# A change to a kernel

A Trainium2 kernel in raw Bass. Each change is traced through the code before it is run; then its result is given, and at the end why.

## The inputs

From the reference program:

~~~python
D_MODEL = 2048
BATCH = 1
SEQ = 256
DEPTH = 1
DEC_BATCH = 1
DEC_SEQ = 64
PAST_LEN = 256
CHUNK = 64
N_HEADS = 8
QK_NOPE = 128
ROPE_DIM = 64
V_DIM = 128
Q_LORA = 512
KV_LORA = 512
ATTN_W = N_HEADS * V_DIM
CONV_CH = D_MODEL - ATTN_W
D_MIX = ATTN_W + CONV_CH
CONV_W = 3
D_IN = Q_LORA + KV_LORA + ROPE_DIM + 3 * CONV_CH
IN_SPLITS = (Q_LORA, Q_LORA + KV_LORA, Q_LORA + KV_LORA + ROPE_DIM,
             Q_LORA + KV_LORA + ROPE_DIM + CONV_CH, Q_LORA + KV_LORA + ROPE_DIM + 2 * CONV_CH)
N_GROUPS = 4
EXPERTS_PER_GROUP = 8
N_EXPERTS = N_GROUPS * EXPERTS_PER_GROUP
TOP_K = 2
D_FF_EXPERT = 512
MOE_BLOCK = 128
QBLK = 128
ROPE_THETA = 10000.0
EPS = 1e-6
ATTN_SCALE = (QK_NOPE + ROPE_DIM) ** -0.5
kernel_name = 'hymba_mla_shortconv_hiermoe_stream_step'
~~~

The reference program's inputs, by name, type and shape:

~~~text
x_prompt: float32 [1, 256, 2048]
x_sample: float32 [1, 64, 2048]
cache_kv_latent: float32 [1, 1, 256, 512]
cache_k_rope: float32 [1, 1, 256, 64]
state_conv: float32 [1, 1, 2, 1024]
norm_mix: float32 [1, 2048]
w_in: float32 [1, 2048, 4160]
norm_q: float32 [1, 512]
w_uq: float32 [1, 512, 1536]
norm_kv: float32 [1, 512]
w_uk: float32 [1, 512, 8, 128]
w_uv: float32 [1, 512, 8, 128]
conv_w: float32 [1, 3, 1024]
norm_attn_out: float32 [1, 1024]
norm_conv_out: float32 [1, 1024]
w_o: float32 [1, 2048, 2048]
norm_ffn: float32 [1, 2048]
w_router_group: float32 [1, 2048, 4]
b_router_group: float32 [1, 4]
w_router_expert: float32 [1, 2048, 4, 8]
b_router_expert: float32 [1, 4, 8]
w_gate: float32 [1, 32, 2048, 512]
w_up: float32 [1, 32, 2048, 512]
w_down: float32 [1, 32, 512, 2048]
norm_final: float32 [2048]
~~~

## The kernel

This version passes the check below. Parts that the changes do not touch are left out, as marked.

~~~python
from contextlib import ExitStack
import concourse.bass as bass
from concourse import mybir
F32 = mybir.dt.float32
F32R = mybir.dt.float32r
I32 = mybir.dt.int32
U32 = mybir.dt.uint32
ALU = mybir.AluOpType
ACT = mybir.ActivationFunctionType
AX = mybir.AxisListType.X
P = 128
D = 2048
SEQ, DEC, PAST = 256, 64, 256
T = SEQ + DEC
TILES = ((0, 128), (128, 128), (256, 64))
CHUNK = 64
H = 8
NOPE, ROPE, VD = 128, 64, 128
QKD = NOPE + ROPE
QL, KL = 512, 512
CH = 1024
NCH = CH // P
KC = D // P
LC = QL // P
KEYS = T + PAST
G, EPG = 4, 8
NE = G * EPG
FF = 512
B = 32
MAXB = -(-T // B)
EPS = 1e-6
SCALE = float(QKD) ** -0.5
SLOTS = 6
SLOT = 4096
RB = 6
SSQ_BANK, ACC_BANK = 6, 7
COMB_BANKS = (5, 6, 7, 1, 4, 2, 0, 3)
NEG = -3.0e38
C_ID, C_ROT, C_TRI, C_DUP, C_DROT = 0, 128, 256, 384, 512
C_FOLD, C_THR, C_IOTA, C_COS = 640, 704, 704 + MAXB, 704 + MAXB + P
C_SIN = C_COS + T
C_ALL = C_SIN + T
P_MIX, P_Q, P_KV, P_CONV, P_AO, P_CO, P_ST, P_FFN = 0, 16, 20, 24, 48, 56, 64, 80
P_ALL = 96
W_CQ, W_KV, W_KR, W_CONV, W_UV, W_PAIR, W_O = 0, 2, 4, 5, 17, 18, 22
W_END = 30
SPLIT_SLOTS = 4
def slot_of_item(n):
    return n % SPLIT_SLOTS if n < W_UV else (n - W_UV + 1) % (SPLIT_SLOTS - 1)
def projections():
    p = [(f"cq{m}", W_CQ + m // 2, P * (m % 2), P) for m in range(LC)]
    p += [(f"ckv{m}", W_KV + m // 2, P * (m % 2), P) for m in range(LC)]
    p += [("kr", W_KR, 0, ROPE)]
    for j in range(NCH // 2):
        p += [(f"{name}{2 * j + i}", W_CONV + 3 * j + k, P * i, P) for k, name in enumerate("ChB") for i in range(2)]
    return p
KT = ((0, 128), (128, 128), (256, 128), (384, 128), (512, 64))
# ... lines 58 to 70 left out
    def pair_jobs(p):
        return ([(f"qr{p}", "act")] + [(f"q{2 * p + i}", "act") for i in range(2)]
                + [(f"K{2 * p}_0", "dve"), (f"qrot{p}", "dve"), (f"K{2 * p}_1", "dve")]
                + [(f"K{2 * p + 1}_{s}", "dve") for s in range(2)])
# ... lines 75 to 87 left out
def trunk_layer_kernel(nc: bass.Bass, a):
# ... lines 89 to 91 left out
    for name, engine in jobs:
# ... lines 93 to 95 left out
    with ExitStack() as ctx:
        def sb(name, shape, dt=F32):
            return ctx.enter_context(nc.sbuf_tensor(name, shape, dt))
        def sem(name):
            return ctx.enter_context(nc.semaphore(name))
# ... lines 101 to 123 left out
        ps = ctx.enter_context(nc.psum_tensor("ps", [P, 8, 512], F32))
# ... lines 125 to 140 left out
        UE = T + 4
# ... lines 142 to 204 left out
        gain_last = r2[:, 2 * D:3 * D]
        xg = cq[:, :, :].rearrange("p c t -> p (c t)")[:, b_end:b_end + 512].rearrange("p (c j s) -> p c j s", c=4, j=4)
        gsb = work[:, 0:512]
        hsb = [b[:, :].rearrange("p (c q) -> p c q", c=4) for b in (work[:, 512:1024], const[:, C_COS:C_COS + 512])]
        yb = krt[:, 0:512]
        gT = const[:, C_ROT:C_ROT + T]
        gsbx = yx = work[:, w0 - 960:w0 - 448]
        gTx = work[:, w0 - 448:w0 - 128]
        hTx = work[:, w0 - 128:w0].rearrange("p (c s) -> p c s", c=4)
        sil = work[:, w0:w0 + 128].rearrange("p (c s) -> p c s", c=4)
        hT = work[:, w0 + 128:w0 + 256].rearrange("p (c s) -> p c s", c=4)
        xx = work[:, 4294:4806].rearrange("p (c j s) -> p c j s", c=4, j=4)
        assert w0 + 256 <= 2560 and b_end + 512 <= LC * T
        eq, eqg, eqx = (work[:, 2560 + 192 * k:2752 + 192 * k].rearrange("p (i k s) -> p i k s", i=3, k=2) for k in range(3))
        pick, pickr, pickx, pickrx = (work[:, 3136 + 96 * k:3232 + 96 * k].rearrange("p (i s) -> p i s", i=3) for k in range(4))
        gpick, gpickx = (work[:, 3520 + 384 * k:3904 + 384 * k].rearrange("p (i s) -> p i s", i=3) for k in range(2))
        placeg = work[:, 4288:4294].rearrange("p (i k) -> p i k", i=3)
# ... lines 222 to 246 left out
        gates_ready, x_gates = sem("gates_ready"), sem("x_gates")
        pick_ready, gathered, g_copied, transposed = sem("pick_ready"), sem("gathered"), sem("g_copied"), sem("transposed")
        xg_ready, weights_used, h_copied, folded = sem("xg_ready"), sem("weights_used"), sem("h_copied"), sem("folded")
        silu_ready, hT_ready, y_copied = sem("silu_ready"), sem("hT_ready"), sem("y_copied")
        gt_full, gt_copied, comb_full, comb_added = sem("gt_full"), sem("gt_copied"), sem("comb_full"), sem("comb_added")
        x_pick, x_gathered, x_copied, x_transposed = sem("x_pick"), sem("x_gathered"), sem("x_copied"), sem("x_transposed")
        x_ready, x_hcopied, x_folded = sem("x_ready"), sem("x_hcopied"), sem("x_folded")
        x_silu, x_hT, x_ycopied, extra_used = sem("x_silu"), sem("x_hT"), sem("x_ycopied"), [sem(f"extra_used{s}") for s in range(3)]
        x_gtfull, x_gtcopied, x_full, x_added = sem("x_gtfull"), sem("x_gtcopied"), sem("x_full"), sem("x_added")
# ... lines 256 to 265 left out
        def bank(name):
            return ps[:, job_index[name] % RB, :]
        def full(name):
            return job_index[name] + 1
        def claim(pe, name):
            n = job_index[name] - RB
            if n >= 0:
                before, engine = jobs[n]
                pe.wait_ge(drained[engine], drain_count[before])
            return bank(name)
        def slot_count(n):
            return 32 * sum(1 for k in range(n + 1) if slot_of_item(k) == slot_of_item(n))
        def expert_count(s):
            return 16 + 32 * sum(1 for k in range(W_END) if slot_of_item(k) == s)
        def wslot(n):
            return ring[:, slot_of_item(n), :]
        def w_raw(u, half):
            _, n, col, width = splits[u]
            w = wslot(n)[:, 0:KC * (256 if width == P else width)].rearrange("p (c n) -> p c n", c=KC)
            return w[:, 8 * half:8 * half + 8, col:col + width]
        def o_raw(v):
            w = wslot(W_O + v // 4).rearrange("p (c n) -> p c n", c=8)
            return w[:, 2 * (v % 4):2 * (v % 4) + 2, :]
        def wait_pair_used(engine, v):
            if v % 8 == 7:
                engine.wait_ge(psum_full, full(f"wo{v // 8}_1"))
            else:
                engine.wait_ge(o_used, v + 1 - v // 8)
        def phase1_weights():
            def cols(n, first, count, last):
                v = wslot(n)[:, 0:KC * count].rearrange("p (c n) -> p c n", c=KC)
                return n, [(v[:, k:k + 8, :], w_in[:, k:k + 8, first:first + count]) for k in (0, 8)], last
            for m in range(2):
                yield cols(W_CQ + m, 256 * m, 256, f"cq{2 * m + 1}")
# ... lines 300 to 303 left out
            for j in range(NCH // 2):
                for k, (first, job) in enumerate(((base + CH, "C"), (base + 2 * CH, "h"), (base, "B"))):
                    yield cols(W_CONV + 3 * j + k, first + 256 * j, 256, f"{job}{2 * j + 1}")
            v = wslot(W_UV).rearrange("p (c n) -> p c n", c=LC)
            yield W_UV, [(v[:, k:k + 2, :], w_uv[:, k:k + 2, :]) for k in (0, 2)], "V4_1"
# ... lines 309 to 323 left out
        def rows_of(m, w):
            return w.rearrange("(p c) n -> p (c n)", c=KC if m < 2 else 4)
# ... lines 326 to 345 left out
        def wait_slot_free(sp, last):
            if last in split_index:
                sp.wait_ge(w_lo_ready, 2 * split_index[last] + 2)
            elif last.startswith("half"):
                sp.wait_ge(wo_half_used, int(last[4:]) + 1)
            else:
                sp.wait_ge(psum_full, full(last))
        block = ctx.enter_context(nc.Block())
        @block.sync
        def _(sp):
# ... lines 356 to 359 left out
            for n, parts, _ in w1:
                if item_before[n] is not None:
                    wait_slot_free(sp, used_by[item_before[n]])
                for dst, src in parts:
# ... lines 364 to 373 left out
            def expert_rows(name, m, e):
                return rows_of(m, a[name][0, bass.ds(e, 1)].rearrange("a b c -> (a b) c"))
            def up_down_next(e, dst, signal):
                used = sp.value_load(tables[0:1, 3, bass.ds(e, 1)], min_val=1, max_val=65)
                sp.wait_ge(weights_used, e * 3 - 1)
                sp.wait_ge(extra_used[1], used)
                sp.dma_start(ring[:, 2:4, :].rearrange("p s n -> p (s n)"), expert_rows("w_up", 1, e)).then_inc(slot_full[2], 16)
                sp.wait_ge(weights_used, e * 3)
                sp.wait_ge(extra_used[2], used)
                sp.dma_start(ring[:, 4:6, :].rearrange("p s n -> p (s n)"), expert_rows("w_down", 2, e)).then_inc(slot_full[4], 16)
                sp.wait_ge(extra_used[0], used)
                sp.dma_start(dst, expert_rows("w_gate", 0, e + 1)).then_inc(signal, 16)
# ... lines 386 to 389 left out
            used = sp.value_load(tables[0:1, 3, NE - 1:NE], min_val=1, max_val=65)
            sp.wait_ge(weights_used, NE * 3 - 4)
            sp.wait_ge(extra_used[1], used)
            sp.dma_start(ring[:, 2:4, :].rearrange("p s n -> p (s n)"), rows_of(1, a["w_up"][0, NE - 1])).then_inc(slot_full[2], 16)
            sp.wait_ge(weights_used, NE * 3 - 3)
            sp.wait_ge(extra_used[2], used)
            for c in range(4):
# ... lines 397 to 431 left out
            def running_sum(acc, count, ready, summed):
                for c in range(count):
                    ready(c)
                    src = sq[:, c % 2, :]
                    if c:
                        pool.wait_ge(summed, c)
                        ins = pool.tensor_tensor(acc, acc, src, ALU.add)
                    else:
                        ins = pool.tensor_copy(acc, src)
                    ins.then_inc(summed, 1)
# ... lines 442 to 452 left out
        def _(pe):
            def wait_weights(n):
                pe.wait_ge(slot_full[slot_of_item(n)], slot_count(n))
# ... lines 456 to 483 left out
            def sum_squares(summed, count, src, bank):
                pe.wait_ge(summed, count)
                pe.matmul(ps[:, bank, 0:T], ones[:, :], src, start=True, stop=True).then_inc(ssq_full, 1)
# ... lines 487 to 569 left out
                def score(out, t0, tn, k0, kn):
                    pe.matmul(out, q[:, i, t0:t0 + tn], k[:, i, k0:k0 + kn], start=True, stop=False)
                    return pe.matmul(out, q[64 * i:64 * i + 64, 2, t0:t0 + tn], krt[64 * i:64 * i + 64, k0:k0 + kn], start=False, stop=True)
# ... lines 573 to 577 left out
            def probabilities_T(h):
                pe.wait_ge(p_ready, h + 1)
                b, pr = claim(pe, f"PT{h}a"), pb[h % 2]
                for k in range(3):
                    last = pe.transpose(b[:, P * k:P * (k + 1)], pr[:, P * k:P * (k + 1)], ident)
                last.then_inc(psum_full, 1)
                b = claim(pe, f"PT{h}b")
                for k in range(3):
                    kn = KT[2 + k][1]
                    last = pe.transpose(b[0:kn, 64 * k:64 * k + 64], pr[0:64, 384 + P * k:384 + P * k + kn], ident[0:64, 0:64])
                last.then_inc(psum_full, 1)
# ... lines 589 to 612 left out
            def output(n):
                b = [claim(pe, f"wo{n}_{i}") for i in range(3)]
                for half in range(2):
# ... lines 616 to 619 left out
                    for j in range(8):
# ... lines 621 to 627 left out
                        if j % 2 == 0:
                            pe.wait_ge(o_lo_ready, v + 1)
                        first, final = half == 0 and j == 0, half == 1 and j == 7
                        for i in range(2):
                            rows = slice(P * i, P * (i + 1))
                            hi, lo = o_hi[:, v % 4, j % 2, :], o_lo[:, v % 4, j % 2, :]
                            pe.matmul(b[i], m_hi[:, c, rows], hi, start=first, stop=False)
                            pe.matmul(b[i], m_hi[:, c, rows], lo, start=False, stop=False)
                            last = pe.matmul(b[i], m_lo[:, c, rows], hi, start=False, stop=final)
                            if final:
                                last.then_inc(psum_full, 1)
                        if j % 2 and not final:
                            last.then_inc(o_used, 1)
                    for j in range(8):
# ... lines 642 to 645 left out
            def router_transpose(n, i):
                tn = TILES[i][1]
                pe.wait_ge(drained["dve"], drain_count[f"wo{n}_{i}"])
                b = claim(pe, f"rt{n}_{i}")
                for c in range(4):
                    f = 512 * n + P * c
                    last = pe.transpose(b[:, c * tn:(c + 1) * tn], xtile[0:tn, i, f:f + P], ident[0:tn, 0:tn])
                last.then_inc(psum_full, 1)
            def router_logits(n, i):
                tn = TILES[i][1]
                pe.wait_ge(drained["act"], drain_count[f"rt{n}_{i}"])
                for c in range(4):
                    last = pe.matmul(ps[0:tn, ACC_BANK, 36 * i:36 * i + 36], rtb[(3 * n + i) % 2][:, c, 0:tn], wr[:, 4 * n + c, :],
                                     start=n == 0 and i == 0 and c == 0, stop=n == 3 and c == 3, skip_group_check=True)
                last.then_inc(logits_full, 1)
            def router(n):
                router_transpose(n, 0)
                router_transpose(n, 1)
                router_logits(n, 0)
                router_transpose(n, 2)
                router_logits(n, 1)
                router_logits(n, 2)
# ... lines 668 to 676 left out
            def keep_clock(count, b):
                for _ in range(count):
                    pe.matmul(ps[:, b, :], ident, const[:, 0:512], start=True, stop=True)
# ... lines 680 to 684 left out
            pe.matmul(b[:, 32:64], ones[:, :], hot2[:, 0, :], start=True, stop=False)
            pe.matmul(b[:, 32:64], tri, hot2[:, 1, :], start=False, stop=True)
            pe.matmul(b[0:64, 64:96], ones[:, 0:64], hot2[:, 0, :], start=True, stop=False)
            pe.matmul(b[0:64, 64:96], ones[:, 0:64], hot2[:, 1, :], start=False, stop=False)
            pe.matmul(b[0:64, 64:96], tri[0:64, 0:64], hot2[0:64, 2, :], start=False, stop=True).then_inc(route_pe, 1)
            for i, (t0, tn) in enumerate(TILES):
                last = pe.matmul(ps[:, ACC_BANK, 0:NE], ones[0:tn, :], hot2[0:tn, i, :], start=i == 0, stop=i == 2)
            last.then_inc(route_pe, 1)
            def gather(pk, bank, signal):
                for i, (t0, tn) in enumerate(TILES):
                    for j in range(4):
                        last = pe.matmul(ps[B * j:B * (j + 1), bank, :], pk[0:tn, i, :],
                                         xn[0:tn, i, 4 * j:4 * j + 4, :].rearrange("t c q -> t (c q)"), start=i == 0, stop=i == 2)
                last.then_inc(signal, 1)
            def gathered_T(src, bank, signal):
                for c in range(4):
                    last = pe.transpose(ps[:, bank, P * c:P * (c + 1)], src[:, P * c:P * (c + 1)], ident)
                last.then_inc(signal, 1)
            def gates_T(src, signal):
                for i, (t0, tn) in enumerate(TILES):
                    last = pe.transpose(ps[:, 0, t0:t0 + tn], src[0:tn, i, :], ident[0:tn, 0:tn])
                last.then_inc(signal, 1)
            def gate_full(e, odd):
                if odd:
                    pe.wait_ge(gate_b_full, e * 8 + 8)
                else:
                    pe.wait_ge(slot_full[0], e * 8 + expert_count(0))
                    pe.wait_ge(slot_full[1], expert_count(1))
            def matrix_full(m, e):
                pe.wait_ge(slot_full[2 * m], e * 16 + expert_count(2 * m))
                pe.wait_ge(slot_full[2 * m + 1], expert_count(2 * m + 1))
            def gate_or_up(x, m, odd, bank):
                if m == 0 and odd:
                    w = gate_b[:, :].rearrange("p (c n) -> p c n", c=KC)
                else:
                    w = ring[:, 2 * m:2 * m + 2, :].rearrange("p s (c n) -> p (s c) n", c=8)
                for k in range(KC):
                    r = B * (k % 4)
                    last = pe.matmul(ps[r:r + B, bank, :], x[:, k % 4, k // 4, :], w[:, k, :], start=k < 4, stop=k >= KC - 4)
                return last
            def fold(m):
                for c in range(4):
                    last = pe.matmul(ps[:, 3, 64 * c + B * m:64 * c + B * m + B], hsb[m][:, c, :], const[:, C_FOLD:C_FOLD + B],
                                     start=True, stop=True)
                return last
            def down_full(e):
                matrix_full(2, e)
            def last_down_full(e):
                pe.wait_ge(slot_full[5], expert_count(5))
                for c in range(4):
                    pe.wait_ge(down_last[c], 16)
            def down(h, by_piece=False):
                w = ring[:, 4:6, :].rearrange("p s (c n) -> p (s c) n", c=2)
                for c in range(4):
                    if by_piece:
                        pe.wait_ge(down_last[c], 16)
                    for j in range(4):
                        last = pe.matmul(ps[B * j:B * (j + 1), 4, :], h[:, c, :], w[:, c, 512 * j:512 * j + 512],
                                         start=c == 0, stop=c == 3)
                return last
            def combine(gates, rows, full_sem, free_sem, base):
                for u in range(12):
                    (t0, tn), n = TILES[u // 4], u % 4
                    if u >= 8:
                        pe.wait_ge(free_sem, base + (u - 7))
                    r = slice(B * n, B * (n + 1))
                    pe.matmul(ps[0:tn, COMB_BANKS[u % 8], :], gates[r, t0:t0 + tn], rows[r, :],
                              start=True, stop=True).then_inc(full_sem, 1)
            def extra_blocks(e, at, odd, down_full):
                count = pe.value_load(tables[0:1, 1, at], min_val=1, max_val=MAXB)
                with pe.If(count > 1):
                    before = pe.value_load(tables[0:1, 0, at], min_val=0, max_val=64)
                    with pe.Fori(1, count) as k:
                        x = before + k
                        pe.wait_ge(x_ready, x)
                        pe.wait_ge(x_added, x * 12)
                        for m in range(2):
                            gate_or_up(xx, m, odd, 5 + m).then_inc(extra_used[m], 1)
                        pe.wait_ge(x_pick, x + 1)
                        gather(pickrx, 7, x_gathered)
                        pe.wait_ge(x_hcopied, x * 2)
                        pe.wait_ge(hT_ready, e + 1)
                        fold(0)
                        fold(1).then_inc(x_folded, 1)
                        pe.wait_ge(gt_copied, e + 1)
                        pe.wait_ge(x_gates, x)
                        gates_T(gpickx, x_gtfull)
                        pe.wait_ge(x_copied, x + 1)
                        pe.wait_ge(xg_ready, e + 2)
                        gathered_T(gsbx, 1, x_transposed)
                        pe.wait_ge(x_hT, x)
                        down_full(e)
                        down(hTx).then_inc(extra_used[2], 1)
                        pe.wait_ge(x_gtcopied, x)
                        pe.wait_ge(x_ready, x + 1)
                        pe.wait_ge(x_ycopied, x)
                        combine(gTx, yx, x_full, x_added, x * 12)
                        pe.wait_ge(x_added, x * 12 + 5)
            def expert(e, at, odd, first, last):
                added = e * 12 + 12
                pe.wait_ge(xg_ready, e + 1)
                pe.wait_ge(comb_added, e * 12 + 6)
                gate_full(e, odd)
                gate_or_up(xg, 0, odd, 2).then_inc(weights_used, 1)
                if first:
                    pe.wait_ge(x_pick, 1)
                    gather(pickrx, 7, x_gathered)
                pe.wait_ge(comb_added, e * 12 + 8)
                pe.wait_ge(pick_ready, e + 2)
                gather(pickr, 0, gathered)
                pe.wait_ge(h_copied, e * 2 + 1)
                fold(0).then_inc(folded, 1)
                if first:
                    pe.wait_ge(x_copied, 1)
                    gathered_T(gsbx, 1, x_transposed)
                matrix_full(1, e)
                gate_or_up(xg, 1, odd, 4).then_inc(weights_used, 1)
                pe.wait_ge(g_copied, e + 2)
                pe.wait_ge(comb_added, added)
                if first:
                    pe.wait_ge(x_ready, 1)
                gathered_T(gsb, 1, transposed)
                pe.wait_ge(h_copied, e * 2 + 2)
                fold(1).then_inc(folded, 1)
                pe.wait_ge(gates_ready, e + 1)
                gates_T(gpick, gt_full)
                extra_blocks(e, at, odd, last_down_full if last else down_full)
                pe.wait_ge(hT_ready, e + 1)
                if not last:
                    down_full(e)
                down(hT, last).then_inc(weights_used, 1)
                drained_extra = pe.value_load(tables[0:1, 2, at], min_val=12, max_val=12 * 65)
                pe.wait_ge(x_added, drained_extra)
                pe.wait_ge(xg_ready, e + 2)
                pe.wait_ge(gt_copied, e + 1)
                pe.wait_ge(y_copied, e + 1)
                combine(gT, yb, comb_full, comb_added, added)
            for m in range(3):
                pe.sem_inc(extra_used[m], 1)
            keep_clock(3, 5)
            pe.wait_ge(pick_ready, 1)
            gather(pickr, 0, gathered)
            pe.wait_ge(g_copied, 1)
            gathered_T(gsb, 1, transposed)
            pe.wait_ge(routed, 4)
            expert(0, slice(0, 1), False, True, False)
            with pe.Fori(1, NE - 2, 2) as e:
                expert(e, bass.ds(e, 1), True, False, False)
                expert(e + 1, bass.ds(e + 1, 1), False, False, False)
            expert(NE - 1, slice(NE - 1, NE), True, False, True)
        @block.scalar
        def _(act):
            def drain(name, ins):
                ins.then_inc(drained["act"], 1)
            loads = ((P_MIX, a["norm_mix"], 16), (P_Q, a["norm_q"], 4), (P_KV, a["norm_kv"], 4),
                     (P_AO, a["norm_attn_out"], 8), (P_FFN, a["norm_ffn"], 16))
            for first, src, n in loads:
                act.dma_start(par_rows[first:first + n, :], src.rearrange("a (c p) -> (a c) p", p=P)).then_inc(s_par, 16)
            act.wait_ge(s_ones, 2)
            act.activation(small[:, 63:64], eps_col, ACT.Sqrt)
            for i, (t0, tn) in enumerate(TILES):
                act.wait_ge(s_x[i], 16)
                act.activation(xnorm[i][0:tn, :], xtile[0:tn, i, :], ACT.Square, accum_out=xss[0:tn, i:i + 1]).then_inc(x_squared, 1)
                act.wait_ge(x_squared, i + 1)
                act.activation(xsd[0:tn, i:i + 1], xss[0:tn, i:i + 1], ACT.Sqrt, bias=eps_col[0:tn, :], scale=1.0 / D).then_inc(x_rooted, 1)
            act.wait_ge(psum_full, full("par"))
            drain("par", act.copy(par[:, :], bank("par")[:, 0:P_ALL]))
            def split_hi(u):
                if u >= len(splits):
                    return
                _, n, _, width = splits[u]
                act.wait_ge(slot_full[slot_of_item(n)], slot_count(n))
                if u >= 2:
                    act.wait_ge(psum_full, full(splits[u - 2][0]))
                for half in range(2):
                    act.copy(w_hi[:, u % 2, 8 * half:8 * half + 8, 0:width], w_raw(u, half)).then_inc(w_hi_ready, 1)
            for k in range(4):
                for i, (t0, tn) in enumerate(TILES):
                    act.wait_ge(drained["dve"], drain_count[f"xt{i}_{k}"])
                    act.copy(xT_hi[:, 4 * k:4 * k + 4, t0:t0 + tn], xT_raw[:, (3 * k + i) % 2, :, 0:tn]).then_inc(xT_hi_ready, 1)
                if k in (1, 3):
                    split_hi(k // 2)
            def root_of(which, src, width):
                act.activation(rs, src, ACT.Sqrt, bias=eps_col[:, :], scale=1.0 / width).then_inc(rooted, 1)
            def latent(name, dst, sqd):
                for m in range(LC):
                    split_hi(split_index[f"{name}{m}"] + 2)
                    if name == "ckv" and m == 3:
                        act.wait_ge(ssq_full, 1)
                        root_of("q", ps[:, SSQ_BANK, 0:T], QL)
                    act.wait_ge(psum_full, full(f"{name}{m}"))
                    act.copy(dst[:, m, 0:T], bank(f"{name}{m}")[:, 0:T])
                    drain("", act.activation(sqd[:, m, :], bank(f"{name}{m}")[:, 0:T], ACT.Square))
            latent("cq", cq, sq_q)
            latent("ckv", ckv, sq_kv)
            split_hi(split_index["kr"] + 2)
            act.wait_ge(psum_full, full("kr"))
            drain("kr", act.copy(kraw, bank("kr")[0:ROPE, 0:T]))
            for i in range(2):
                act.wait_ge(psum_full, full(f"cc{i}"))
                drain("cc", act.copy(ckv[:, :, T + P * i:T + P * (i + 1)], bank(f"cc{i}").rearrange("p (c k) -> p c k", c=LC)))
            act.wait_ge(psum_full, full("ckr"))
            drain("ckr", act.copy(krt[:, T:T + 256], bank("ckr")[:, 0:256]))
            def conv_square(c):
                act.wait_ge(drained["dve"], drain_count[f"B{c}"])
                if c >= 2:
                    act.wait_ge(conv_summed, c - 1)
                act.activation(sq[:, c % 2, :], mix[:, 8 + c, :], ACT.Square).then_inc(conv_squared, 1)
            for j in range(NCH // 2):
                for i in range(2):
                    split_hi(split_index[f"C{2 * j + i}"] + 2)
                    act.wait_ge(psum_full, full(f"C{2 * j + i}"))
                    if j:
                        act.wait_ge(drained["dve"], drain_count[f"h{2 * (j - 1) + i}"])
                    drain("C", act.copy(csb[:, i, :], bank(f"C{2 * j + i}")[:, 0:T]))
                    if j == i == 0:
                        act.wait_ge(ssq_full, 2)
                        act.wait_ge(normed, LC)
                        root_of("kv", ps[:, ACC_BANK, 0:T], KL)
                    if j:
                        conv_square(2 * (j - 1) + i)
                for name in "hB":
                    for i in range(2):
                        split_hi(split_index[f"{name}{2 * j + i}"] + 2)
                if j == 0:
                    for i, (t0, tn) in enumerate(TILES):
                        act.wait_ge(psum_full, full(f"okv{i}"))
                        drain("okv", act.copy(okv[0:tn, i, :], bank(f"okv{i}")[0:tn, :]))
                    act.wait_ge(psum_full, full("okr"))
                    act.copy(okr[:, 0:2, :], bank("okr")[:, 0:2 * ROPE].rearrange("p (i r) -> p i r", i=2))
                    drain("okr", act.copy(okr[0:64, 2, :], bank("okr")[0:64, 2 * ROPE:3 * ROPE]))
            for k, (k0, kn) in enumerate(KT):
                for v in range(2):
                    act.wait_ge(psum_full, full(f"V{k}_{v}"))
                    drain("V", act.copy(vals[0:kn, k, 512 * v:512 * v + 512], bank(f"V{k}_{v}")[0:kn, :]))
                if k < 1:
                    conv_square(NCH - 2)
                    conv_square(NCH - 1)
            act.wait_ge(ssq_full, 3)
            act.wait_ge(normed, 2 * LC)
# ... lines 925 to 927 left out
            def queries(p):
                act.wait_ge(psum_full, full(f"qr{p}"))
                if p:
                    act.wait_ge(q_ready, p)
                drain("qr", act.copy(qraw, bank(f"qr{p}")[:, 0:T]))
                for i in range(2):
                    act.wait_ge(psum_full, full(f"q{2 * p + i}"))
                    drain("q", act.copy(qt[:, p % 2, i, :], bank(f"q{2 * p + i}")[:, 0:T]))
# ... lines 936 to 941 left out
                def e(out, src, r0, rn, col):
                    return act.activation(out, src, ACT.Exp, bias=nb_[i][r0:r0 + rn, col:col + 1], scale=SCALE,
                                          accum_out=sm[i][r0:r0 + rn, col:col + 1])
                e(pr[0:64, 0:64], a_[0:64, 0:64], 0, 64, 0)
                e(pr[64:128, 0:128], a_[64:128, 0:128], 64, 64, 0)
                e(pr[0:64, 128:320], a_[0:64, 128:320], 0, 64, 1)
                drain("Sa", e(pr[64:128, 128:384], a_[64:128, 128:384], 64, 64, 1))
                drain("Sb", e(pr[0:64, 384:704], b_[0:64, 0:320], 0, 64, 2))
            def head_out(h):
                if h == 0:
                    act.wait_ge(s_out, 64)
                act.wait_ge(psum_full, full(f"PV{h}"))
                b = bank(f"PV{h}")
                act.copy(mix[:, h, :], b[:, 0:T])
                if h >= 2:
                    act.wait_ge(heads_summed, h - 1)
                drain("PV", act.activation(sq[:, h % 2, :], b[:, 0:T], ACT.Square))
            def mix_hi(c):
                act.copy(m_hi[:, c, :], mix[:, c, 0:SEQ]).then_inc(m_hi_ready, 1)
            def w_o_hi(first, end):
                for v in range(first, end):
                    act.wait_ge(slot_full[slot_of_item(W_O + v // 4)], slot_count(W_O + v // 4))
                    if v >= 4:
                        wait_pair_used(act, v - 4)
                    act.copy(o_hi[:, v % 4], o_raw(v)).then_inc(o_hi_ready, 1)
            queries(0)
            for p in range(H // 2):
                exps(2 * p)
                exps(2 * p + 1)
                if p == 0:
                    act.wait_ge(normed, 2 * LC + NCH)
                if p + 1 < H // 2:
                    queries(p + 1)
                mix_hi(NCH + 2 * p)
                mix_hi(NCH + 2 * p + 1)
                if p in (1, 2):
                    w_o_hi(2 * p - 2, 2 * p)
                head_out(2 * p)
                head_out(2 * p + 1)
            act.wait_ge(ssq_full, 4)
            act.wait_ge(normed, 16)
            root_of("attn", ps[:, SSQ_BANK, 0:T], H * VD)
            for p in range(H // 2):
                w_o_hi(4 + p, 5 + p)
                for h in (2 * p, 2 * p + 1):
                    act.wait_ge(normed, 16 + h + 1)
                    mix_hi(h)
            def squares(n):
                for i, (t0, tn) in enumerate(TILES):
                    act.wait_ge(drained["dve"], drain_count[f"wo{n}_{i}"])
                    if n or i:
                        act.wait_ge(h_squared, 3 * n + i)
                    act.activation(junk[0:tn, :], xtile[0:tn, i, 512 * n:512 * n + 512], ACT.Square,
                                   accum_out=hss[0:tn, i, n:n + 1]).then_inc(h_squared, 1)
            def router_copies(n):
                for i, (t0, tn) in enumerate(TILES):
                    act.wait_ge(psum_full, full(f"rt{n}_{i}"))
                    u = 3 * n + i
                    if u >= 2:
                        act.wait_ge(logits_full, u - 1)
                    drain("rt", act.copy(rtb[u % 2][:, :, 0:tn], bank(f"rt{n}_{i}")[:, 0:4 * tn].rearrange("p (c t) -> p c t", c=4)))
            for n in range(1, 4):
                w_o_hi(8 * n + (3 if n > 1 else 0), 8 * n + 4)
                squares(n - 1)
                w_o_hi(8 * n + 4, min(8 * n + 11, 32))
                router_copies(n - 1)
            squares(3)
            router_copies(3)
            act.wait_ge(route_in, 1)
            act.activation(hsd, hsum, ACT.Sqrt, bias=eps_col[:, :], scale=1.0 / D).then_inc(route_act, 1)
            act.wait_ge(route_in, 2)
            act.activation(gx, gx, ACT.Exp).then_inc(route_act, 1)
            act.wait_ge(route_in, 3)
            act.activation(ev, dv, ACT.Exp).then_inc(route_act, 1)
            def copy_gathered(dst, bank, src_full, value, signal):
                act.wait_ge(src_full, value)
                act.copy(dst, ps[:, bank, :]).then_inc(signal, 1)
            def copy_xT(dst, bank, src_full, value, signal):
                act.wait_ge(src_full, value)
                act.copy(dst.rearrange("p c j s -> p (c j s)"), ps[:, bank, :]).then_inc(signal, 1)
            def copy_half(m, bank, signal):
                act.copy(hsb[m].rearrange("p c q -> p q c"), ps[:, bank, :].rearrange("p (q c) -> p q c", c=4)).then_inc(signal, 1)
            def silu(signal):
                act.activation(sil, ps[:, 3, 0:256].rearrange("p (c m s) -> p c m s", c=4, m=2)[:, :, 0, :], ACT.Silu).then_inc(signal, 1)
            def extra_blocks(e, at):
                count = act.value_load(tables[0:1, 1, at], min_val=1, max_val=MAXB)
                with act.If(count > 1):
                    before = act.value_load(tables[0:1, 0, at], min_val=0, max_val=64)
                    with act.Fori(1, count) as k:
                        x = before + k
                        for m in range(2):
                            act.wait_ge(extra_used[m], x + 1)
                            copy_half(m, 5 + m, x_hcopied)
                        copy_gathered(gsbx, 7, x_gathered, x + 1, x_copied)
                        act.wait_ge(x_folded, x)
                        silu(x_silu)
                        act.wait_ge(x_gtfull, x)
                        act.wait_ge(x_added, x * 12)
                        act.copy(gTx, ps[:, 0, 0:T]).then_inc(x_gtcopied, 1)
                        copy_xT(xx, 1, x_transposed, x + 1, x_ready)
                        act.wait_ge(extra_used[2], x + 1)
                        act.copy(yx, ps[:, 4, :]).then_inc(x_ycopied, 1)
            copy_gathered(gsb, 0, gathered, 1, g_copied)
            copy_xT(xg, 1, transposed, 1, xg_ready)
            act.wait_ge(routed, 4)
            copy_gathered(gsbx, 7, x_gathered, 1, x_copied)
            def expert(e, first):
                act.wait_ge(weights_used, e * 3 + 1)
                copy_half(0, 2, h_copied)
                copy_gathered(gsb, 0, gathered, e + 2, g_copied)
                if first:
                    copy_xT(xx, 1, x_transposed, 1, x_ready)
                act.wait_ge(folded, e * 2 + 1)
                silu(silu_ready)
                act.wait_ge(weights_used, e * 3 + 2)
                copy_half(1, 4, h_copied)
                copy_xT(xg, 1, transposed, e + 2, xg_ready)
                act.wait_ge(gt_full, e + 2)
                act.copy(gT, ps[:, 0, 0:T]).then_inc(gt_copied, 1)
                extra_blocks(e, slice(0, 1) if first else bass.ds(e, 1))
                act.wait_ge(weights_used, e * 3 + 3)
                act.copy(yb, ps[:, 4, :]).then_inc(y_copied, 1)
            expert(0, True)
            with act.Fori(1, NE) as e:
                expert(e, False)
            used = act.value_load(tables[0:1, 2, NE - 1:NE], min_val=12, max_val=12 * 65)
            act.wait_ge(x_added, used)
            for i, (t0, tn) in enumerate(TILES):
                act.wait_ge(comb_added, 12 * NE + 4 * (i + 1))
                act.activation(r2[0:tn, 0:D], xtile[0:tn, i, :], ACT.Square, accum_out=xss[0:tn, i:i + 1]).then_inc(fin_squared, 1)
                act.wait_ge(fin_squared, i + 1)
                act.activation(xsd[0:tn, i:i + 1], xss[0:tn, i:i + 1], ACT.Sqrt, bias=eps_col[0:tn, :], scale=1.0 / D).then_inc(fin_rooted, 1)
        @block.vector
        def _(dve):
            step = [0]
            def link(ins):
                step[0] += 1
                ins.then_inc(dve_step, 1)
                dve.wait_ge(dve_step, step[0])
            def drain(name, ins):
                ins.then_inc(drained["dve"], 1)
            dve.memset(ones[:, :], 1.0).then_inc(s_ones, 1)
            dve.memset(eps_col, EPS).then_inc(s_ones, 1)
            def scale_x(i):
                tn = TILES[i][1]
                dve.wait_ge(x_rooted, i + 1)
                link(dve.reciprocal(xrs[0:tn, i:i + 1], xsd[0:tn, i:i + 1]))
                dve.tensor_scalar(xnorm[i][0:tn, :], xtile[0:tn, i, :], xrs[0:tn, i:i + 1], None, ALU.mult).then_inc(x_scaled, 1)
            def xT_low(v):
                k, i = v // 3, v % 3
                t0, tn = TILES[i]
                dve.wait_ge(xT_hi_ready, v + 1)
                dve.tensor_tensor(xT_lo[:, 4 * k:4 * k + 4, t0:t0 + tn], xT_raw[:, v % 2, :, 0:tn],
                                  xT_hi[:, 4 * k:4 * k + 4, t0:t0 + tn].bitcast(F32), ALU.subtract).then_inc(xT_lo_ready, 1)
            def xT_jobs(first, end):
                for v in range(first, end):
                    k, i = v // 3, v % 3
                    tn = TILES[i][1]
                    if v >= 2:
                        dve.wait_ge(xT_lo_ready, v - 1)
                    dve.wait_ge(psum_full, full(f"xt{i}_{k}"))
                    drain("xt", dve.tensor_tensor(
                        xT_raw[:, v % 2, :, 0:tn], bank(f"xt{i}_{k}")[:, 0:4 * tn].rearrange("p (c t) -> p c t", c=4),
                        par[:, P_MIX + 4 * k:P_MIX + 4 * k + 4].unsqueeze(2).to_broadcast([P, 4, tn]), ALU.mult))
                    if v:
                        xT_low(v - 1)
            def split_lo(u):
                if u >= len(splits):
                    return
                width = splits[u][3]
                for half in range(2):
                    dve.wait_ge(w_hi_ready, 2 * u + half + 1)
                    f = slice(8 * half, 8 * half + 8)
                    dve.tensor_tensor(w_lo[:, u % 2, f, 0:width], w_raw(u, half), w_hi[:, u % 2, f, 0:width].bitcast(F32),
                                      ALU.subtract).then_inc(w_lo_ready, 1)
            scale_x(0)
            scale_x(1)
            scale_x(2)
            dve.wait_ge(drained["act"], drain_count["par"])
            xT_jobs(0, 6)
            split_lo(0)
            xT_jobs(6, 12)
            xT_low(11)
            for u in range(1, split_index["kr"] + 1):
                split_lo(u)
            def scale_chunks(which, chunks, gains):
                dve.wait_ge(rooted, which)
                link(dve.reciprocal(rs, rs))
                for m, dst in enumerate(chunks):
                    dve.scalar_tensor_tensor(dst, dst, par[:, gains + m:gains + m + 1], rs, ALU.mult, ALU.mult).then_inc(normed, 1)
            def rotate(out, plain, swapped, a_, b_, name):
                if name == "krrot":
                    dve.wait_ge(psum_full, full("krdup"))
                    drain("krdup", dve.tensor_tensor(a_, plain, cos, ALU.mult))
                else:
                    link(dve.tensor_tensor(a_, plain, cos, ALU.mult))
                dve.wait_ge(psum_full, full(name))
                drain(name, dve.tensor_tensor(b_, swapped, sin, ALU.mult))
                dve.wait_ge(drained["dve"], drain_count[name])
                return dve.tensor_tensor(out, a_, b_, ALU.add)
            scale_chunks(1, [cq[:, m, :] for m in range(LC)], P_Q)
            split_lo(split_index["C0"])
            split_lo(split_index["C1"])
            rotate(krt[:, 0:T], bank("krdup")[:, 0:T], bank("krrot")[:, 0:T], rot_a, rot_b, "krrot").then_inc(kr_ready, 1)
            split_lo(split_index["h0"])
            scale_chunks(2, [ckv[:, m, 0:T] for m in range(LC)], P_KV)
            split_lo(split_index["h1"])
            link(dve.memset(uext[:, :, 0:2], 0.0))
            for k in range(2):
                link(dve.tensor_copy(uext[:, :, SEQ + 2 + k], par[:, P_ST + NCH * k:P_ST + NCH * (k + 1)]))
            def conv_input(c):
                dve.wait_ge(psum_full, full(f"h{c}"))
                dve.wait_ge(drained["act"], drain_count[f"C{c}"])
                b = bank(f"h{c}")
                link(dve.tensor_tensor(uext[:, c, 2:SEQ + 2], b[:, 0:SEQ], csb[:, c % 2, 0:SEQ], ALU.mult))
                drain("h", dve.tensor_tensor(uext[:, c, SEQ + 4:UE], b[:, SEQ:T], csb[:, c % 2, SEQ:T], ALU.mult))
                dve.wait_ge(drained["dve"], drain_count[f"h{c}"])
            def conv(c):
                tap = [par[:, P_CONV + NCH * j + c:P_CONV + NCH * j + c + 1] for j in range(3)]
                link(dve.tensor_scalar(cv, uext[:, c, 2:UE], tap[2], None, ALU.mult))
                for j in (1, 0):
                    link(dve.scalar_tensor_tensor(cv, uext[:, c, j:j + UE - 2], tap[j], cv, ALU.mult, ALU.add))
                dve.wait_ge(psum_full, full(f"B{c}"))
                b = bank(f"B{c}")
                link(dve.tensor_tensor(mix[:, 8 + c, 0:SEQ], b[:, 0:SEQ], cv[:, 0:SEQ], ALU.mult))
                drain("B", dve.tensor_tensor(mix[:, 8 + c, SEQ:T], b[:, SEQ:T], cv[:, SEQ + 2:UE - 2], ALU.mult))
                dve.wait_ge(drained["dve"], drain_count[f"B{c}"])
# ... lines 1169 to 1187 left out
            def keys(p):
                for i in range(2):
                    for s, (k0, kn) in enumerate(((0, 256), (256, 320))):
                        name = f"K{2 * p + i}_{s}"
                        dve.wait_ge(psum_full, full(name))
                        drain(name, dve.tensor_copy(kt[:, p % 2, i, k0:k0 + kn], bank(name)[:, 0:kn]))
                        if i == s == 0:
                            dve.wait_ge(drained["act"], drain_count[f"qr{p}"])
                            rotate(qt[:, p % 2, 2, :], qraw, bank(f"qrot{p}")[:, 0:T], att_a, att_b, f"qrot{p}").then_inc(q_ready, 1)
            def mix_low(v):
                c = (v + NCH) % KC
                dve.wait_ge(m_hi_ready, v + 1)
                dve.tensor_tensor(m_lo[:, c, 0:SEQ], mix[:, c, 0:SEQ], m_hi[:, c, :].bitcast(F32), ALU.subtract).then_inc(m_lo_ready, 1)
            def w_o_low(first, end):
                for v in range(first, end):
                    dve.wait_ge(o_hi_ready, v + 1)
                    dve.tensor_tensor(o_lo[:, v % 4], o_raw(v), o_hi[:, v % 4].bitcast(F32), ALU.subtract).then_inc(o_lo_ready, 1)
            def maxima(h):
                i = h % 2
                a_, b_ = bank(f"S{h}a"), bank(f"S{h}b")
                dve.wait_ge(psum_full, full(f"S{h}b"))
                for out, src in ((mx[i][0:64, 0:1], a_[0:64, 0:64]), (mx[i][64:128, 0:1], a_[64:128, 0:128]),
                                 (mx[i][0:64, 1:2], a_[0:64, 128:320]), (mx[i][64:128, 1:2], a_[64:128, 128:384])):
                    dve.tensor_reduce(out, src, AX, ALU.max)
                link(dve.tensor_reduce(mx[i][0:64, 2:3], b_[0:64, 0:320], AX, ALU.max))
                dve.tensor_scalar(nb_[i], mx[i], -SCALE, None, ALU.mult).then_inc(max_ready, 1)
            def normalise(h):
                i, pr = h % 2, pb[h % 2]
                dve.wait_ge(drained["act"], drain_count[f"S{h}b"])
                link(dve.reciprocal(sm[i], sm[i]))
                dve.tensor_scalar(pr[:, 0:128], pr[:, 0:128], sm[i][:, 0:1], None, ALU.mult)
                dve.tensor_scalar(pr[:, 128:384], pr[:, 128:384], sm[i][:, 1:2], None, ALU.mult)
                dve.tensor_scalar(pr[0:64, 384:704], pr[0:64, 384:704], sm[i][0:64, 2:3], None, ALU.mult).then_inc(p_ready, 1)
            def probs_T(h):
                pt = ptb[h % 2]
                dve.wait_ge(psum_full, full(f"PT{h}a"))
                drain("PTa", dve.tensor_copy(pt[:, 0:384], bank(f"PT{h}a")[:, 0:384]))
                dve.wait_ge(psum_full, full(f"PT{h}b"))
                dve.tensor_copy(pt[:, 384:512], bank(f"PT{h}b")[:, 0:128])
                drain("PTb", dve.tensor_copy(pt[0:64, 512:576], bank(f"PT{h}b")[0:64, 128:192]))
# ... lines 1228 to 1325 left out
            def matches(link, where, eq):
                link(dve.tensor_tensor(eq, const[:, C_IOTA:C_IOTA + B].unsqueeze(1).unsqueeze(1).to_broadcast([P, 3, 2, B]),
                                       where.unsqueeze(3).to_broadcast([P, 3, 2, B]), ALU.is_equal))
            def pick_tokens(link, eq, pick, pickr, signal):
                link(dve.tensor_tensor(pick, eq[:, :, 0, :], eq[:, :, 1, :], ALU.add))
                dve.tensor_tensor(pickr, pick, hrs.unsqueeze(2).to_broadcast([P, 3, B]), ALU.mult).then_inc(signal, 1)
            def pick_gates(link, eq, gpick, signal):
                link(dve.tensor_tensor(eq, eq, gate.unsqueeze(3).to_broadcast([P, 3, 2, B]), ALU.mult))
                g = [eq[:, :, k, :].unsqueeze(2).to_broadcast([P, 3, 4, B]) for k in range(2)]
                dve.tensor_tensor(gpick.rearrange("p i (r s) -> p i r s", r=4), g[0], g[1], ALU.add).then_inc(signal, 1)
            def add_results(full_sem, base, signal):
                for u in range(12):
                    i, n = u // 4, u % 4
                    tn = TILES[i][1]
                    dve.wait_ge(full_sem, base + (u + 1))
                    h = xtile[0:tn, i, 512 * n:512 * n + 512]
                    dve.tensor_tensor(h, ps[0:tn, COMB_BANKS[u % 8], :], h, ALU.add).then_inc(signal, 1)
            def times_up(out, signal):
                dve.tensor_tensor(out, sil, ps[:, 3, 0:256].rearrange("p (c m s) -> p c m s", c=4, m=2)[:, :, 1, :],
                                  ALU.mult).then_inc(signal, 1)
            x_links = 4
            def extra_blocks(e):
                count = dve.value_load(tables[0:1, 1, bass.ds(e, 1)], min_val=1, max_val=MAXB)
                with dve.If(count > 1):
                    before = dve.value_load(tables[0:1, 0, bass.ds(e, 1)], min_val=0, max_val=64)
                    with dve.Fori(1, count) as k:
                        x = before + k
                        done = [0]
                        def link_x(ins):
                            done[0] += 1
                            ins.then_inc(x_step, 1)
                            dve.wait_ge(x_step, x * x_links + done[0])
                        dve.wait_ge(x_gathered, x)
                        pick_extra(link_x)
                        dve.wait_ge(x_silu, x)
                        times_up(hTx, x_hT)
                        dve.wait_ge(x_gtfull, x)
                        pick_gates(link_x, eqx, gpickx, x_gates)
                        assert done[0] == x_links
                        add_results(x_full, before * 12 + (k * 12 - 12), x_added)
            def pick_extra(link):
                link(dve.tensor_scalar(placex, placex, float(-B), None, ALU.add))
                matches(link, placex, eqx)
                pick_tokens(link, eqx, pickx, pickrx, x_pick)
            link(dve.tensor_copy(placeg, place))
            matches(link, place, eq)
# ... lines 1372 to 1382 left out
            dve.sem_inc(gt_full, 1)
            dve.sem_inc(comb_added, 12)
            dve.sem_inc(x_added, 12)
            dve.sem_inc(x_step, x_links)
# ... lines 1387 to 1399 left out
            with dve.Fori(0, NE) as e:
                done = [0]
                def link_e(ins):
                    done[0] += 1
                    ins.then_inc(blk_step, 1)
                    dve.wait_ge(blk_step, e * links + done[0])
# ... lines 1406 to 1413 left out
                assert done[0] == links, done
                dve.wait_ge(silu_ready, e + 1)
                dve.wait_ge(folded, e * 2 + 2)
                times_up(hT, hT_ready)
                extra_blocks(e)
                add_results(comb_full, e * 12, comb_added)
            dve.wait_ge(s_gfin, 16)
            for i, (t0, tn) in enumerate(TILES):
# ... lines 1422 to 1425 left out
def shape_constants():
# ... lines 1427 to 1445 left out
    c[:, C_COS:C_COS + T] = np.tile(np.cos(angle), (4, 1))
    c[:, C_SIN:C_SIN + T] = np.tile(np.sin(angle), (4, 1))
    return c
_INS = ["x_prompt", "x_sample", "cache_kv_latent", "cache_k_rope", "state_conv", "norm_mix", "w_in", "norm_q",
# ... lines 1450 to 1452 left out
_OUTS = {
# ... lines 1454 to 1457 left out
def kernel(**inputs):
# ... lines 1459 to 1464 left out
    a = {name[3:]: nc.dram_tensor(name, v.shape, mybir.dt.from_np(v.dtype), kind="ExternalInput").ap()
         for name, v in arrays.items()}
    for name, shape in _OUTS.items():
        a[name] = nc.dram_tensor(f"out_{name}", shape, F32, kind="ExternalOutput").ap()
# ... lines 1469 to 1472 left out
~~~

## The check

Each version is built for the chip and then run in the instruction-level simulator with its race detector on. The run must end, and the outputs must be finite and agree with the reference within bounds. A version can fail by a data race, a semaphore race, a deadlock, NaN or inf, wrong values, a read of memory that it has not written, or a refusal by the build. The simulator fills memory that was never written with NaN and refuses most reads of bytes that still belong to an earlier tile.

## Change 1, to the kernel above

~~~diff
--- before.py
+++ after.py
@@ -787,25 +787,27 @@
                 gate_full(e, odd)
                 gate_or_up(xg, 0, odd, 2).then_inc(weights_used, 1)
                 if first:
-                    pe.wait_ge(x_pick, 1)
-                    gather(pickrx, 7, x_gathered)
+                    matrix_full(1, e)
+                    gate_or_up(xg, 1, odd, 4).then_inc(weights_used, 1)
                 pe.wait_ge(comb_added, e * 12 + 8)
                 pe.wait_ge(pick_ready, e + 2)
                 gather(pickr, 0, gathered)
                 pe.wait_ge(h_copied, e * 2 + 1)
                 fold(0).then_inc(folded, 1)
-                if first:
-                    pe.wait_ge(x_copied, 1)
-                    gathered_T(gsbx, 1, x_transposed)
-                matrix_full(1, e)
-                gate_or_up(xg, 1, odd, 4).then_inc(weights_used, 1)
+                if not first:
+                    matrix_full(1, e)
+                    gate_or_up(xg, 1, odd, 4).then_inc(weights_used, 1)
                 pe.wait_ge(g_copied, e + 2)
                 pe.wait_ge(comb_added, added)
-                if first:
-                    pe.wait_ge(x_ready, 1)
                 gathered_T(gsb, 1, transposed)
                 pe.wait_ge(h_copied, e * 2 + 2)
                 fold(1).then_inc(folded, 1)
+                if first:
+                    pe.wait_ge(x_pick, 1)
+                    gather(pickrx, 7, x_gathered)
+                    pe.wait_ge(xg_ready, 2)
+                    pe.wait_ge(x_copied, 1)
+                    gathered_T(gsbx, 1, x_transposed)
                 pe.wait_ge(gates_ready, e + 1)
                 gates_T(gpick, gt_full)
                 extra_blocks(e, at, odd, last_down_full if last else down_full)
@@ -816,6 +818,8 @@
                 drained_extra = pe.value_load(tables[0:1, 2, at], min_val=12, max_val=12 * 65)
                 pe.wait_ge(x_added, drained_extra)
                 pe.wait_ge(xg_ready, e + 2)
+                if first:
+                    pe.wait_ge(x_ready, 1)
                 pe.wait_ge(gt_copied, e + 1)
                 pe.wait_ge(y_copied, e + 1)
                 combine(gT, yb, comb_full, comb_added, added)
@@ -1044,18 +1048,22 @@
             copy_gathered(gsb, 0, gathered, 1, g_copied)
             copy_xT(xg, 1, transposed, 1, xg_ready)
             act.wait_ge(routed, 4)
-            copy_gathered(gsbx, 7, x_gathered, 1, x_copied)
             def expert(e, first):
                 act.wait_ge(weights_used, e * 3 + 1)
                 copy_half(0, 2, h_copied)
+                if first:
+                    act.wait_ge(weights_used, e * 3 + 2)
+                    copy_half(1, 4, h_copied)
                 copy_gathered(gsb, 0, gathered, e + 2, g_copied)
-                if first:
-                    copy_xT(xx, 1, x_transposed, 1, x_ready)
                 act.wait_ge(folded, e * 2 + 1)
                 silu(silu_ready)
-                act.wait_ge(weights_used, e * 3 + 2)
-                copy_half(1, 4, h_copied)
+                if not first:
+                    act.wait_ge(weights_used, e * 3 + 2)
+                    copy_half(1, 4, h_copied)
                 copy_xT(xg, 1, transposed, e + 2, xg_ready)
+                if first:
+                    copy_gathered(gsbx, 7, x_gathered, 1, x_copied)
+                    copy_xT(xx, 1, x_transposed, 1, x_ready)
                 act.wait_ge(gt_full, e + 2)
                 act.copy(gT, ps[:, 0, 0:T]).then_inc(gt_copied, 1)
                 extra_blocks(e, slice(0, 1) if first else bass.ds(e, 1))
~~~

### Trace

1. The diff, hunk by hunk.
 - PE `expert`, first hunk: for `first`, the extra gather into bank 7 leaves its early place, and the up matmul into bank 4 (`weights_used`) moves ahead of `gather(pickr, 0, gathered)` and `fold(0)`. For other experts the up matmul stays put. `gathered_T(gsbx, 1, x_transposed)` and its waits move behind `fold(1)`, with a new wait `xg_ready` 2.
 - PE, second hunk: `pe.wait_ge(x_ready, 1)` moves to just before `combine`.
 - ACT: the bank 7 copy to `gsbx` moves inside `expert`, after `copy_xT(xg, ...)`. For `first`, `copy_half(1, 4, h_copied)` moves ahead of `copy_gathered` and `silu`. The bank 1 copy to `xx` follows the `gsbx` copy.

2. PE for expert 0, written out. Gate to bank 2 (`weights_used` 1); up to bank 4 (2); wait `comb_added` 8 and `pick_ready` 2; gather to bank 0 (`gathered` 2); wait `h_copied` 1; `fold(0)` to bank 3 (`folded` 1); wait `g_copied` 2 and `comb_added` 12; transposes to bank 1 (`transposed` 2); wait `h_copied` 2; `fold(1)` to bank 3 (`folded` 2); wait `x_pick` 1; gather to bank 7 (`x_gathered` 1); wait `xg_ready` 2 and `x_copied` 1; transposes to bank 1 (`x_transposed` 1); gates to bank 0.

3. ACT for expert 0. Wait `weights_used` 1; read bank 2 (`h_copied` 1); wait `weights_used` 2; read bank 4 (`h_copied` 2); wait `gathered` 2; read bank 0 (`g_copied` 2); wait `folded` 1; silu from bank 3 (`silu_ready` 1); wait `transposed` 2; read bank 1 (`xg_ready` 2); wait `x_gathered` 1; read bank 7 (`x_copied` 1); wait `x_transposed` 1; read bank 1 (`x_ready` 1); wait `gt_full` 2.

4. Can these two orders block each other? `h_copied` 2 needs only `weights_used` 2, which precedes it on PE. `g_copied` 2 needs `gathered` 2, also earlier. `xg_ready` 2 needs `transposed` 2, issued before PE waits for it. `x_copied` 1 needs `x_gathered` 1, which needs `x_pick` 1. Its first increment sits in DVE lines that are left out, and the old PE code waited for it even earlier. Closed: no cycle in the printed order.

5. Is bank 4 free at the earlier up matmul? `COMB_BANKS` puts bank 4 at u = 4, and `pe.wait_ge(comb_added, e * 12 + 6)` covers five adds. For e = 0 the DVE's `dve.sem_inc(comb_added, 12)` meets it. The weights are covered by `matrix_full(1, e)`, moved together with the matmul. Operand `xg` is covered by `xg_ready` 1. It is rewritten only by the ACT copy after `transposed` 2, and those transposes follow the up matmul on PE, whose matmuls complete in program order. Closed.

6. Does SP count anything differently? `weights_used` is still gate 1, up 2, down 3. `up_down_next` for e = 1 waits `e * 3 - 1` = 2, so the up slot is replaced only after the up matmul. Closed by that line.

7. Bank 1 now holds the main transposes first and the extra ones second. Reader one, the `xg` copy, signals `xg_ready` 2, and PE waits for it before `gathered_T(gsbx, ...)`. Reader two signals `x_ready` 1. The next writer is either the extra block's transposes, behind `pe.wait_ge(x_ready, x)` with x at least 1, or `combine` at u = 3, behind the added `pe.wait_ge(x_ready, 1)`. Closed.

8. Bank 7: written after `fold(1)`, read by ACT with `x_copied` 1, and PE waits on that before the bank 1 transposes, so also before `combine` at u = 2 and the extra gather. `pickrx` is rewritten by DVE only behind `dve.wait_ge(x_gathered, x)`. `gsbx` is written once here, and the next writing copy is later on ACT behind `x_gathered` x + 1, issued after the bank 1 transposes that read it. Closed.

9. Bank 0: the ACT read ends at `g_copied` 2, and `gates_T` comes later on PE. Closed. Bank 2: its read signals `h_copied` 1, waited before `fold(0)`; the next writer is `combine`. Closed.

10. Bank 3 needs the same treatment. Writers are `fold(0)` at columns `64 * c` to `64 * c + 31` and `fold(1)` at `64 * c + 32` to `64 * c + 63`, all 128 partitions each. Reader is `silu` on ACT, taking `[:, :, 0, :]` of `ps[:, 3, 0:256]`; then DVE `times_up`. DVE waits `silu_ready` e + 1 and `folded` e * 2 + 2, so it is behind both. What holds `fold(1)` behind the silu read?

11. Old order: ACT ran `silu(silu_ready)` and then `copy_half(1, 4, h_copied)`. The ScalarE queue is strict FIFO by the Trainium skill (TensorE page), and the second `h_copied` came from the later instruction. PE's `pe.wait_ge(h_copied, e * 2 + 2)` therefore placed `fold(1)` behind silu. The `not first` branch keeps that order, so experts 1 to 31 stay covered: at e = 16, `h_copied` 34 is signalled after the silu of expert 16.

12. New order at e = 0: `h_copied` 2 is signalled before `copy_gathered` and before `silu`. The other waits between `fold(0)` and `fold(1)` are `g_copied` 2, also before silu on ACT, and `comb_added` 12, met by the initial increment. `gathered_T(gsb, 1, transposed)` waits for nothing else. `silu_ready` is not waited by PE anywhere before `fold(1)`; the first PE wait that covers silu is `hT_ready`, later.

13. Do they also meet in time? After `g_copied` 2 both engines are released: ACT goes to silu once `folded` 1 is in, and PE runs four transposes and then the four short matmuls of `fold(1)`. The Trainium skill (ScalarE page) gives an immediate ACTIVATE 186 ns plus 0.833 ns per element, about 290 ns for 128 elements, so overlap with PE's short run is plausible. In either case no semaphore orders the pair.

14. Do disjoint columns excuse it? The bytes differ, yet the PSUM page of the Trainium skill says a TensorE write and a ScalarE read on one bank and quadrant at once raise `PSUM_COLLISION` even at disjoint columns, and asks for guarding by bank. Both accesses span all four quadrants of bank 3.

15. Could the values be wrong first? Each `fold` matmul has `start=True`, and nothing later accumulates onto those columns, so clearing the written bits does no numeric harm. Results would be finite and right if the overlap were harmless.

16. Forecast. Deadlock, weight slots and banks 0, 1, 2, 4 and 7 all close. What remains is certain in the ordering graph: `fold(1)` of expert 0 writes bank 3 with nothing placing it after ACT's silu read of the same bank, since the early `copy_half(1, ...)` took the covering signal away. The expected result is a race report of the PSUM bank kind. The doubt is whether the detector compares whole banks or only the bytes touched, which are disjoint here.

Verdict before the run: it fails with a data race (chance of passing: 24 in 100).

### Result

The version failed with a data race.

~~~text
PsumBankConflict: PSUM bank conflict (core 0): Activation READ(ps) and the earlier PE WRITE(ps) both use PSUM bank 3, partitions 0-31, and nothing orders them: the earlier instruction is PE instruction #2613 and engine Activation is only synchronized with PE instructions through #2605.
Prior Instruction I-3361 :  PE Matmult out=[dt.float32@ps_set+1760:[[4096, 128], [1, 32]]] in=[dt.float32@const_set+640:[[1482, 128], [1, 32]], dt.float32@const_set+1226:[[1482, 128], [1, 128]]] start_tensor_calc=True stop_tensor_calc=True tile_size=(128, 128) tile_position=(0, 0)  update:S[folded]++1
Current Instruction I-5137 : ACT Activation wait:S[folded]>=1 out=[dt.float32@work_set+2296:[[4960, 128], [1, 128]]] in=[dt.float32@ps_set+1536:[[4096, 128], [64, 4], [1, 32]], 0, 1, 0] func=ActivationFunctionType.Silu  update:S[silu_ready]++1
~~~

## Trying a fix

Steps 10 to 14 found it: PE #2613 is the last matmul of `fold(1)` in bank 3, I-5137 is the silu, and #2605 is the `folded` 1 fold. A repair can order `fold(1)` after `silu_ready` 1; a PE wait keeps the early `copy_half(1, ...)`.

~~~diff
--- before.py
+++ after.py
@@ -801,4 +801,6 @@
                 pe.wait_ge(comb_added, added)
                 gathered_T(gsb, 1, transposed)
+                if first:
+                    pe.wait_ge(silu_ready, 1)
                 pe.wait_ge(h_copied, e * 2 + 2)
                 fold(1).then_inc(folded, 1)
~~~

The wait places expert 0's `fold(1)` behind the silu read. It cannot block: silu needs `gathered` 2 and `folded` 1, both issued earlier on PE, and ACT's two preceding `copy_half` waits are met too. `silu_ready` 2 comes only after `folded` 3, hence after this wait, so the count is safe. The remaining risk is a fault that the stopped run hid, in the moved bank 7 gather or in left-out lines. Chance of passing: 88 in 100.

The patched version passed the check.

The run confirms that the added wait removes the reported conflict and that no deadlock or second fault shows in the simulator; the patched version was not run on a chip. The patch cures the fault with just the missing order. It gives up the overlap with silu of expert 0's `fold(1)` and of the extra gather queued behind it on PE, and the early `copy_half(1, 4, h_copied)` stays. Putting that copy behind `silu(silu_ready)` again would also serve, but would undo that line.

## Why change 1 failed

The deciding rule is on the PSUM page of the Trainium skill: accesses by two engines have to be kept apart by bank and quadrant, so disjoint columns do not help. Before the change, the second `h_copied` came from an ACT instruction behind silu, and that one wait also covered bank 3. A chip is exposed whenever the two accesses overlap; not run.

The trace in hindsight. Steps 10 to 12 decided it. Step 5 miscounts with "covers five adds": the wait on `e * 12 + 6` covers six, while bank 4 at u = 4 needs five, so its closure stands. Step 12 is wrong that the first PE wait that covers silu is `hT_ready`: `pe.wait_ge(xg_ready, 2)`, right after the extra gather, already covers it, because the `xg` copy is behind silu on ACT; it too comes after `fold(1)`, so the finding stands. Step 4 leaned on the left-out first increment of `x_pick`, and said so. The result settles the doubt in step 16: the checker compares the bank and partitions, not the bytes. The pass of the patched version agrees with the closures on deadlock and on the other banks in the simulator.

To carry over. When a copy that signals a shared counter is moved ahead of another read on the same in-order engine, check which later writes relied on that signal to cover the other read, counting PSUM by bank and quadrant even where the columns are disjoint.
